# A change to a kernel

A Trainium2 kernel in Tile for eight cores. Each change is traced through the code before it is run; then its result is given, and at the end why.

## The inputs

From the reference program:

~~~python
D_MODEL = 1024
BATCH = 1
SEQ = 2048
DEPTH = 1
CHUNK = 64
Q_BLOCK = 2 * CHUNK
N_META = 16
HEAD_DIM = 64
SB_HEADS = 8
SB_WIDTH = SB_HEADS * HEAD_DIM
LRU_WIDTH = D_MODEL - SB_WIDTH
LRU_BLOCKS = 8
LRU_BLOCK_DIM = LRU_WIDTH // LRU_BLOCKS
LRU_C = 8.0
LRU_CONV = 4
D_FF = 2816
FFN_CONV = 3
IN_COLS = 3 * SB_WIDTH + 2 * LRU_WIDTH
EPS = 1e-6
kernel_name = "hymba_stickbreak_rglru_convffn"
_drawn_inputs = setup_float32
def setup_float32(seed: int = 0) -> dict:
    key = jax.random.key(0)
    ks = jax.random.split(key, 24)
    f32 = jnp.float32
    def nrm(k, shape, scale):
        return jax.random.normal(k, shape, f32) * scale
    a8 = jax.random.uniform(ks[12], (DEPTH, LRU_WIDTH), f32, 0.9, 0.999)
    a_base = a8 ** (1.0 / LRU_C)
    lru_lambda = jnp.log(a_base) - jnp.log1p(-a_base)
    return {
        "x": nrm(ks[0], (BATCH, SEQ, D_MODEL), 1.0),
        "meta_tokens": nrm(ks[1], (N_META, D_MODEL), 1.0),
        "norm1_g": 1.0 + nrm(ks[2], (DEPTH, D_MODEL), 0.01),
        "w_in": nrm(ks[3], (DEPTH, D_MODEL, IN_COLS), D_MODEL ** -0.5),
        "q_norm_g": 1.0 + nrm(ks[4], (DEPTH, HEAD_DIM), 0.01),
        "k_norm_g": 1.0 + nrm(ks[5], (DEPTH, HEAD_DIM), 0.01),
        "conv_w": nrm(ks[6], (DEPTH, LRU_CONV, LRU_WIDTH), LRU_CONV ** -0.5),
        "conv_b": nrm(ks[7], (DEPTH, LRU_WIDTH), 0.01),
        "w_rg_a": nrm(ks[8], (DEPTH, LRU_BLOCKS, LRU_BLOCK_DIM, LRU_BLOCK_DIM), LRU_BLOCK_DIM ** -0.5),
        "b_rg_a": nrm(ks[9], (DEPTH, LRU_WIDTH), 0.01),
        "w_rg_i": nrm(ks[10], (DEPTH, LRU_BLOCKS, LRU_BLOCK_DIM, LRU_BLOCK_DIM), LRU_BLOCK_DIM ** -0.5),
        "b_rg_i": nrm(ks[11], (DEPTH, LRU_WIDTH), 0.01),
        "lru_lambda": lru_lambda,
        "w_out": nrm(ks[13], (DEPTH, D_MODEL, D_MODEL), D_MODEL ** -0.5),
        "norm2_g": 1.0 + nrm(ks[14], (DEPTH, D_MODEL), 0.01),
        "w_ffn_in": nrm(ks[15], (DEPTH, D_MODEL, 2 * D_FF), D_MODEL ** -0.5),
        "ffn_conv_w": nrm(ks[16], (DEPTH, FFN_CONV, 2 * D_FF), FFN_CONV ** -0.5),
        "ffn_conv_b": nrm(ks[17], (DEPTH, 2 * D_FF), 0.01),
        "w_ffn_out": nrm(ks[18], (DEPTH, D_FF, D_MODEL), D_FF ** -0.5),
    }
def setup_float32(seed=0):
    import zlib
    import numpy as np
    out = dict(_drawn_inputs(seed))
    spreads = {}
    factors = {'norm1_g': 8.0,
     'q_norm_g': 51.186,
     'k_norm_g': 45.778,
     'b_rg_a': 47.665,
     'b_rg_i': 37.288,
     'norm2_g': 41.292,
     'ffn_conv_b': 40.565,
     'conv_b': 7.113}
    for name, (base, spread) in spreads.items():
        noise = np.random.default_rng([zlib.crc32(name.encode()), seed]).standard_normal(out[name].shape)
        drawn = base * np.exp(spread * noise) if base else spread * noise
        out[name] = __import__('jax').numpy.asarray(drawn.astype(out[name].dtype))
    for name, factor in factors.items():
        out[name] = (out[name] * factor).astype(out[name].dtype)
    return out
def setup_inputs():
    return {k: jnp.asarray(v).astype(jnp.bfloat16) for k, v in setup_float32(0).items()}
~~~

## The kernel

This version passes the check below.

~~~python
import heapq
import concourse.bass as bass
import concourse.tile as tile
from concourse import mybir
from concourse.libnrt import PhysicalAddress, get_dma_mask_from_physical, logical_to_physical_core_id
F32 = mybir.dt.float32
BF = mybir.dt.bfloat16
AF = mybir.ActivationFunctionType
OP = mybir.AluOpType
RG = [list(range(8))]
EPS = 1e-6
ALL = ("core_a", "core_b", "hbm")
NB = 17
FIRST = 1040
NFF = 22
def input_shard_spec():
    return {
        "conv_w": (None, None, ALL),
        "conv_b": (None, ALL),
        "w_rg_a": (None, ALL, None, None),
        "b_rg_a": (None, ALL),
        "w_rg_i": (None, ALL, None, None),
        "b_rg_i": (None, ALL),
        "lru_lambda": (None, ALL),
    }
class Bank:
    def __init__(self):
        self.t, self.eng = 0.0, None
class Slots:
    def __init__(self, tiles, banks=None):
        self.tiles = tiles
        self.free = list(range(len(tiles)))
        self.banks = banks or [None] * len(tiles)
class Op:
    def __init__(self, eng, dur, fn, deps, prio, lat, acq, n, use):
        self.eng, self.dur, self.fn, self.prio, self.lat, self.acq, self.n = eng, dur, fn, prio, lat, acq, n
        self.deps = [d for d in deps if d is not None]
        self.use = use
        self.succ = []
        self.rel = []
        self.tile = self.slot = None
        self.nrel = 0
        self.t0 = self.t1 = None
class Gate:
    def __init__(self, slots, op):
        self.slots, self.op = slots, op
class Sched:
    X = 0.11
    BIAS = 1.0
    WAIT = 1.2
    def __init__(self):
        self.ops = []
        self.marks = {}
    def add(self, eng, dur, fn, deps=(), prio=0, lat=0.0, acq=None, rel=(), use=()):
        o = Op(eng, dur, fn, deps, prio, lat, acq, len(self.ops), use)
        self.ops.append(o)
        for a in rel:
            if a is not None:
                a.nrel += 1
                o.rel.append(a)
        return o
    def flex(self, durs, fn, *args, **kw):
        o = self.add("*", durs, None, *args, **kw)
        o.fn = lambda: fn(o.eng)
        return o
    def at(self, t):
        return self.add(None, t, None)
    def run(self):
        for o in self.ops:
            o.left = len(o.deps)
            o.ready = 0.0
            for d in o.deps:
                d.succ.append(o)
        ev = []
        engs = {}
        cnt = [0]
        def push(t, kind, o):
            cnt[0] += 1
            heapq.heappush(ev, (t, cnt[0], kind, o))
        def avail(o, t):
            if o.eng is None:
                push(t + o.dur, "done", o)
                return
            for i, e in enumerate(o.dur if isinstance(o.dur, dict) else (o.eng,)):
                engs.setdefault(e, [0.0, [], e])
                heapq.heappush(engs[e][1], (o.prio, o.n, o))
        def backlog(o, e, t):
            if not isinstance(o.dur, dict):
                return True
            first = next(iter(o.dur))
            if e[2] == first:
                return True
            f = engs[first]
            w = max(0.0, f[0] - t)
            for _, _, q in f[1]:
                if q is not o and q.t0 is None and (q.prio, q.n) < (o.prio, o.n):
                    w += q.dur if not isinstance(q.dur, dict) else q.dur[first]
            return w + o.dur[first] > self.BIAS * o.dur[e[2]] + self.WAIT
        def take(o, e, t):
            bs = [b for b in (u.slot[0].banks[u.slot[1]] for u in o.use) if b]
            if any(b.eng != e and b.t > t + 1e-9 for b in bs):
                return False
            if o.acq is not None:
                for p in o.acq if isinstance(o.acq, (list, tuple)) else [o.acq]:
                    if isinstance(p, Gate):
                        if p.op.t1 is None or p.op.t1 > t:
                            continue
                        p = p.slots
                    ok = [i for i in p.free if not p.banks[i] or p.banks[i].eng == e or p.banks[i].t <= t + 1e-9]
                    if ok:
                        p.free.remove(ok[0])
                        o.slot = (p, ok[0])
                        o.tile = p.tiles[ok[0]]
                        if p.banks[ok[0]]:
                            bs.append(p.banks[ok[0]])
                        break
                else:
                    return False
            d = o.dur[e] if isinstance(o.dur, dict) else o.dur
            for b in bs:
                b.t, b.eng = max(b.t, t + d), e
            return True
        for o in self.ops:
            if not o.left:
                push(0.0, "avail", o)
        order = []
        while ev:
            t = ev[0][0]
            while ev and ev[0][0] <= t + 1e-9:
                _, _, kind, o = heapq.heappop(ev)
                if kind == "avail":
                    avail(o, t)
                elif kind == "done":
                    for a in o.rel:
                        a.nrel -= 1
                        if a.nrel == 0:
                            a.slot[0].free.append(a.slot[1])
                    for s in o.succ:
                        s.left -= 1
                        s.ready = max(s.ready, t + (0.05 if s.eng == o.eng else self.X) + o.lat)
                        if s.left == 0:
                            push(max(t, s.ready), "avail", s)
            for e in engs.values():
                if e[0] > t + 1e-9 or not e[1]:
                    continue
                skipped = []
                while e[1]:
                    x = heapq.heappop(e[1])
                    o = x[2]
                    if o.t0 is not None:
                        continue
                    if backlog(o, e, t) and take(o, e[2], t):
                        if isinstance(o.dur, dict):
                            o.eng, o.dur = e[2], o.dur[e[2]]
                        o.t0, o.t1 = t, t + o.dur
                        e[0] = o.t1
                        order.append(o)
                        push(o.t1, "done", o)
                        push(o.t1, "wake", None)
                        break
                    skipped.append(x)
                for x in skipped:
                    heapq.heappush(e[1], x)
        stuck = [o for o in self.ops if o.eng is not None and o.t0 is None]
        assert not stuck, f"{len(stuck)} operations were never started"
        return order
def pe_t(cols):
    return cols / 2050.0 + 0.03
def act_t(n, psum=True, ptr=0):
    return n / 1200.0 + (0.051 if psum else 0.093) + 0.093 * ptr
def dve_t(n, c=1.0):
    return n * c / 960.0 + 0.07
def pool_t(n):
    return n * 2.56 / 1200.0 + 0.13
def kernel(tc, ins, outs):
    nc = tc.nc
    out = outs[0]
    V, S, G, PE, Q = nc.vector, nc.scalar, nc.gpsimd, nc.tensor, nc.sync
    x, meta, w_in = ins["x"], ins["meta_tokens"], ins["w_in"]
    pid = nc.partition_id()
    pools = []
    def pool(name, bufs=1, space=None):
        cm = tc.tile_pool(name=name, bufs=bufs, **({"space": space} if space else {}))
        p = cm.__enter__()
        pools.append(cm)
        return p
    cst = pool("cst")
    ar = pool("ar")
    off = [0]
    def arena(shape, dt, name, bufs=1):
        n = 1
        for v in shape[1:]:
            n *= v
        n = (n * (4 if dt == F32 else 2) + 31) // 32 * 32
        o = off[0]
        off[0] += n * bufs
        if bufs == 1:
            return lambda: ar.tile(shape, dt, name=name, tag=name, bufs=1, offset=o)
        return lambda: [ar.tile(shape, dt, name=f"{name}{i}", tag=f"{name}{i}", bufs=1, offset=o + i * n)
                        for i in range(bufs)]
    a_xT = arena([128, 8, NB * 128], BF, "xT")
    a_wg = arena([128, 8, 320], BF, "wg")
    a_par_r = arena([44, 5, 128], BF, "par_r")
    a_gq_b = arena([128, 2, 64], BF, "gq_b")
    a_g1r = arena([8, 128], BF, "g1r")
    a_st = arena([128, 8], F32, "st", 4)
    a_rr = arena([128, 3], F32, "rr", 4)
    a_jg = arena([128, 128], BF, "jg")
    a_jk = arena([128, 128], BF, "jk")
    a_pk = arena([128, 6, 64], BF, "pk", 4)
    a_kn = arena([128, 64], F32, "kn", 4)
    size0 = off[0]
    off[0] = 0
    a_r, a_a, a_th, a_u = [arena([128, FIRST], F32, n) for n in ("r", "a", "th", "u")]
    a_xcb, a_ii, a_b, a_yb, a_gy, a_h = [arena([128, FIRST], BF, n) for n in ("xcb", "ii", "b", "yb", "gy", "h")]
    off[0] = 0
    a_hT = arena([128, 8, 130], F32, "hT")
    a_hb, a_sq, a_hn = [arena([128, 8, 130], BF, n) for n in ("hb", "sq", "hn")]
    a_r2 = arena([128, 130], F32, "r2")
    a_A = arena([128, NFF, 128], BF, "A")
    a_t0, a_t1 = [arena([128, 128], F32, n, 4) for n in ("t0", "t1")]
    a_sg, a_ug = [arena([128, 128], F32, n, 3) for n in ("sg", "ug")]
    a_fo = arena([128, 1024], BF, "fo")
    a_w2 = arena([128, 2, 512], BF, "w2", 11)
    off[0] = max(off[0], size0)
    evo = off[0]
    a_T = arena([128, 3, NB * 128], BF, "T")
    a_P = arena([128, 513], F32, "P", 4)
    off[0] = evo
    a_EV = arena([128, 8, 1024], BF, "EV")
    mmp = pool("mm", 1, bass.MemoryType.PSUM)
    def banks(n):
        return [Bank() for _ in range(n)]
    mm = Slots([mmp.tile([128, 512], F32, name=f"mm{i}") for i in range(3)], banks(3))
    zs = Slots([mmp.tile([128, 512], F32, name=f"z{i}") for i in range(2)], banks(2))
    WTt = [mmp.tile([128, 512], F32, name=f"WT{i}") for i in range(2)]
    wbanks = banks(2)
    wts = Slots([t[:].bitcast(BF) for t in WTt], wbanks)
    O4 = mmp.tile([128, 4, 64], F32, name="O4")
    os_ = Slots([O4[:, i, :] for i in range(4)], banks(1) * 4)
    wg = a_wg()
    xT = a_xT()
    g1r = a_g1r()
    lam = cst.tile([128, 1], BF, name="lam")
    with nc.allow_non_contiguous_dma(reason="small per-channel parameters"):
        for hf in range(2):
            G.dma_start(out=lam[64 * hf:64 * hf + 64, :], in_=ins["lru_lambda"][0:1, :].rearrange("o c -> c o"))
    G.dma_start(out=g1r[:], in_=ins["norm1_g"][0, :].rearrange("(k p) -> k p", p=128))
    for i in range(5):
        S.dma_start(out=wg[:, :, i * 64:(i + 1) * 64],
                    in_=w_in[0, :, bass.ds(pid * 64 + i * 512, 64)].rearrange("(k p) c -> p k c", p=128))
    V.memset(xT[:, :, 0:112], 0.0)
    Q.dma_start_transpose(out=xT[:, :, 112:128], in_=meta[:, :])
    w1 = cst.tile([128, 8, 5632], BF, name="w1")
    for a, b in ((0, 256), (256, 512), (512, 1024), (1024, 1536), (1536, 2048)):
        Q.dma_start_transpose(out=xT[:, :, 128 + a:128 + b], in_=x[0, a:b, :])
        if a >= 1024:
            k = (a - 1024) // 128
            Q.dma_start(out=w1[:, k:k + 4, 1792:2816], in_=x[0, a:b, :].rearrange("(b p) d -> p b d", p=128))
    gq_b = a_gq_b()
    G.dma_start(out=gq_b[:, 0, :], in_=ins["q_norm_g"][0:1, :].to_broadcast([128, 64]))
    G.dma_start(out=gq_b[:, 1, :], in_=ins["k_norm_g"][0:1, :].to_broadcast([128, 64]))
    ident = cst.tile([128, 128], BF, name="ident")
    G.memset(ident[:], 1.0)
    G.affine_select(out=ident[:], in_=ident[:], compare_op=OP.is_equal, fill=0.0, base=0,
                    pattern=[[-1, 128]], channel_multiplier=1)
    maskneg = cst.tile([128, 128], BF, name="maskneg")
    G.memset(maskneg[:], 0.0)
    G.affine_select(out=maskneg[:], in_=maskneg[:], compare_op=OP.is_gt, fill=-1e30, base=0,
                    pattern=[[-1, 128]], channel_multiplier=1)
    onesb = cst.tile([128, 128], BF, name="onesb")
    V.memset(onesb[:], 1.0)
    mhalf = cst.tile([128, 3], F32, name="mhalf")
    V.memset(mhalf[:], -0.5)
    identm = cst.tile([128, 128], BF, name="identm")
    V.tensor_scalar(out=identm[:], in0=ident[:], scalar1=1.0 / 1024, scalar2=None, op0=OP.mult)
    epsb = cst.tile([128, 1], F32, name="epsb")
    V.memset(epsb[:], EPS)
    par_r = a_par_r()
    V.memset(par_r[:], 0.0)
    lp_b = cst.tile([128, 8], BF, name="lp_b")
    wa_b = cst.tile([128, 2, 128], BF, name="wa_b")
    V.memset(wa_b[:], 0.0)
    with nc.allow_non_contiguous_dma(reason="small per-channel parameters"):
        G.dma_start(out=lp_b[0:64, 0:4], in_=ins["conv_w"][0].rearrange("t c -> c t"))
        for n, nm in enumerate(("conv_b", "b_rg_a", "b_rg_i")):
            G.dma_start(out=lp_b[0:64, 4 + n:5 + n], in_=ins[nm][0:1, :].rearrange("o c -> c o"))
        for n, nm in enumerate(("w_rg_a", "w_rg_i")):
            G.dma_start(out=wa_b[0:64, n, 0:64], in_=ins[nm][0, 0])
    for t in range(3):
        Q.dma_start(out=par_r[:, t, :], in_=ins["ffn_conv_w"][0, t, :].rearrange("(k p) -> k p", p=128))
    Q.dma_start(out=par_r[:, 3, :], in_=ins["ffn_conv_b"][0, :].rearrange("(k p) -> k p", p=128))
    Q.dma_start(out=par_r[0:8, 4, :], in_=ins["norm2_g"][0, :].rearrange("(k p) -> k p", p=128))
    wo = cst.tile([128, 8, 1024], BF, name="wo")
    pre = nc.dram_tensor("pre", [16, 2, 1024], BF)
    XH = cst.tile([128, 1024], BF, name="XH")
    XO = [cst.tile([128, 1024], BF, name=f"XO{h}") for h in range(2)]
    V.memset(XH[:], 0.0)
    Q.dma_start(out=pre[0, :, :], in_=meta[14:16, :])
    Q.dma_start(out=pre[1:16, :, :], in_=x[0].rearrange("(s p) d -> s p d", p=128)[0:15, 126:128, :])
    for hf in range(2):
        Q.dma_start(out=wo[hf * 64:hf * 64 + 64, :, :],
                    in_=ins["w_out"][0, hf * 512:hf * 512 + 512, :].rearrange("(r p) d -> p r d", p=64))
    for h in range(2):
        Q.dma_start(out=XH[2 * h:2 * h + 2, :], in_=pre[bass.ds(pid + 8 * h, 1), :, :].rearrange("o t d -> (o t) d"))
        Q.dma_start(out=XO[h][:], in_=x[0, bass.ds(pid * 128 + 1024 * h, 128), :])
    wf = ins["w_ffn_in"][0].rearrange("(k p) c -> p k c", p=128)
    def load_w1(q):
        c0, c1 = (0, 768, 1408, 2048)[q], (768, 1408, 2048, 2816)[q]
        for s in range(2):
            Q.dma_start(out=w1[:, :, s * 2816 + c0:s * 2816 + c1], in_=wf[:, :, s * 2816 + c0:s * 2816 + c1])
    sp8 = cst.tile([128, 3], F32, name="sp8")
    S.activation(out=sp8[:, 0:1], in_=lam[:], func=AF.Softplus, scale=-1.0)
    S.activation(out=sp8[:, 1:2], in_=sp8[:, 0:1], func=AF.Copy, scale=-8.0)
    S.activation(out=sp8[:, 2:3], in_=sp8[:, 0:1], func=AF.Copy, scale=-16.0)
    S.activation(out=sp8[:, 0:1], in_=sp8[:, 0:1], func=AF.Copy, scale=8.0)
    warm = cst.tile([128, 1], F32, name="warm")
    S.activation(out=warm[:], in_=sp8[:, 0:1], func=AF.Sigmoid)
    load_w1(0)
    load_w1(1)
    g1_ps = wts.tiles[0][:, 0:8]
    PE.transpose(g1_ps, g1r[:], ident[0:8, 0:8])
    g1 = cst.tile([128, 8], F32, name="g1")
    V.tensor_copy(out=g1[:], in_=g1_ps)
    gqk = cst.tile([128, 64], F32, name="gqk")
    V.tensor_tensor(out=gqk[:], in0=gq_b[:, 0, :], in1=gq_b[:, 1, :], op=OP.mult)
    for k in range(8):
        V.tensor_scalar(out=wg[:, k, :], in0=wg[:, k, :], scalar1=g1[:, k:k + 1], scalar2=None, op0=OP.mult)
    T = a_T()
    VV = cst.tile([128, NB, 64], BF, name="VV")
    SB = [cst.tile([128, 8, 130], BF, name=f"SB{h}") for h in range(2)]
    RV = [cst.tile([128, 8, 130], BF, name=f"RV{h}") for h in range(2)]
    BBt = [cst.tile([128, 513], F32, name=f"BB{i}") for i in range(3)]
    for t in BBt:
        V.memset(t[:, 512:513], 1.0)
    BBs = Slots(BBt)
    Ps = Slots(a_P())
    ws_ = Slots([cst.tile([128, 512], BF, name=f"wq{i}") for i in range(3)])
    wss = Slots([cst.tile([128, 4, 128], BF, name=f"wqs{i}") for i in range(3)])
    OBt = [cst.tile([128, 128], BF, name=f"OB{i}") for i in range(2)]
    for t in OBt:
        V.memset(t[:], 0.0)
    OBs = Slots(OBt)
    par = cst.tile([128, 5, 44], F32, name="par")
    lp = cst.tile([128, 8], F32, name="lp")
    dcv = cst.tile([128, 2, 4, 128], BF, name="dcv")
    dsh = cst.tile([128, 2, 128], BF, name="dsh")
    sc = Sched()
    ENG = {"DVE": V, "POOL": G}
    def copy(e, o, i):
        if e == "ACT":
            S.copy(out=o, in_=i)
        else:
            ENG[e].tensor_copy(out=o, in_=i)
    add, at, flex = sc.add, sc.at, sc.flex
    T_W = at(10.5)
    T_P = at(22.0)
    T_par = at(36.0)
    T_x = {b: at((10.5, 10.5, 10.5, 10.5, 10.5, 14.5, 14.5, 14.5, 14.5, 18.0, 18.0, 18.0, 18.0, 25.0, 25.0, 25.0,
                  25.0)[b]) for b in range(NB)}
    T_n = {b: at(21.5 if b < 13 else 28.5) for b in range(9, NB)}
    T_w1 = [at(45.5), at(53.0)]
    T_wo = at(36.0)
    def f_lp():
        V.tensor_copy(out=lp_b[64:128, 0:7], in_=lp_b[0:64, 0:7])
        V.tensor_copy(out=wa_b[64:128, :, 64:128], in_=wa_b[0:64, :, 0:64])
        V.tensor_copy(out=lp[:, 0:7], in_=lp_b[:, 0:7])
        V.memset(dcv[:], 0.0)
        V.memset(dsh[:], 0.0)
        for q in range(2):
            for k in range(4):
                V.tensor_scalar(out=dcv[0:64, q, k, 64 * q:64 * q + 64], in0=ident[0:64, 0:64], scalar1=lp[0:64, k:k + 1],
                                scalar2=None, op0=OP.mult)
            V.tensor_copy(out=dsh[64:128, q, 64 * q:64 * q + 64], in_=ident[64:128, 64:128])
    o_lp = add("DVE", 2.0, f_lp, [T_P], prio=180)
    o_sp = None
    o_pt = add("PE", 0.3, lambda: [PE.transpose(o_pt.tile[:, 44 * t:44 * t + 44], par_r[:, t, :], ident[0:44, 0:44])
                                   for t in range(5)], [T_par], prio=180, acq=wts)
    o_par = add("DVE", 0.3, lambda: V.tensor_copy(out=par[:], in_=o_pt.tile[:, 0:220].rearrange("p (t c) -> p t c", t=5)),
                [o_pt], prio=180, rel=[o_pt], use=[o_pt])
    sts, rrs, pks, kns = [Slots(a()) for a in (a_st, a_rr, a_pk, a_kn)]
    jg, jk = a_jg(), a_jk()
    jx = [RV[h][:].rearrange("p s c -> p (s c)")[:, 0:1024] for h in range(2)]
    def xn(b):
        return w1[:, b - 9, 1792:2816]
    done_T, done_V, sq_ops = {}, {}, []
    def stage_a(b):
        p = 100 + b
        bs = slice(b * 128, b * 128 + 128)
        def f_mm():
            gr = mmo.tile
            for k in range(8 if b <= 8 else 0):
                PE.matmul(gr[:, 0:128], lhsT=xT[:, k, bs], rhs=xT[:, k, bs], start=(k == 0), stop=(k == 7))
            for k in range(8):
                PE.matmul(gr[:, 128:448], lhsT=xT[:, k, bs], rhs=wg[:, k, :], start=(k == 0), stop=(k == 7))
        mmo = add("PE", pe_t(3584 if b <= 8 else 2560), f_mm, [T_W, T_x[b]], prio=p, acq=mm)
        def pp(a, e):
            return mmo.tile[:, 128 + a:128 + e]
        def f_ss(e):
            if b <= 8:
                V.scalar_tensor_tensor(out=jg[:], in0=mmo.tile[:, 0:128], scalar=1.0, in1=identm[:], op0=OP.mult,
                                       op1=OP.mult, accum_out=so.tile[:, 0:1])
            elif e == "ACT":
                S.activation(out=jx[0], in_=xn(b), func=AF.Square, scale=1.0 / 32, accum_out=so.tile[:, 0:1])
            else:
                V.scalar_tensor_tensor(out=jx[1], in0=xn(b), scalar=1.0 / 1024, in1=xn(b), op0=OP.mult,
                                       op1=OP.mult, accum_out=so.tile[:, 0:1])
        if b <= 8:
            so = flex({"DVE": dve_t(128)}, f_ss, [mmo], prio=p, acq=sts, use=[mmo])
        else:
            so = flex({"ACT": 1.05, "DVE": dve_t(1024)}, f_ss, [T_n[b]], prio=p - 1, acq=sts)
            sq_ops.append(so)
        so2 = add("DVE", 0.07, lambda: V.tensor_scalar(out=so.tile[:, 4:5], in0=so.tile[:, 0:1], scalar1=EPS,
                                                       scalar2=None, op0=OP.add), [so], prio=p)
        def f_sq():
            S.activation(out=jk[:, 0:64], in_=pp(0, 64), func=AF.Square, scale=0.125, accum_out=so.tile[:, 1:2])
            S.activation(out=jk[:, 64:128], in_=pp(64, 128), func=AF.Square, scale=0.125,
                         accum_out=so.tile[:, 2:3])
        sq = add("ACT", 0.4, f_sq, [so, mmo], prio=p, use=[mmo])
        s3 = add("DVE", 0.07, lambda: V.scalar_tensor_tensor(
            out=so.tile[:, 5:7], in0=so.tile[:, 4:5].to_broadcast([128, 2]), scalar=EPS, in1=so.tile[:, 1:3],
            op0=OP.mult, op1=OP.add), [so2, sq], prio=p)
        rr = add("POOL", 0.85, lambda: G.tensor_tensor(out=rr.tile[:], in0=so.tile[:, 4:7], in1=mhalf[:], op=OP.pow),
                 [s3], prio=p, acq=rrs, rel=[so])
        kn = add("DVE", dve_t(64) + 0.06, lambda: V.scalar_tensor_tensor(
            out=kn.tile[:], in0=pp(64, 128), scalar=rr.tile[:, 2:3], in1=gqk[:], op0=OP.mult, op1=OP.mult),
            [rr], prio=p, acq=kns, use=[mmo])
        kh = add("DVE", 0.1, lambda: V.tensor_copy(out=kh.tile[:, 0, :], in_=kn.tile[:]), [kn], prio=p, acq=pks)
        kl = add("POOL", 0.28, lambda: G.tensor_tensor(out=kh.tile[:, 1, :], in0=kn.tile[:], in1=kh.tile[:, 0, :],
                                                       op=OP.subtract), [kh], prio=p, rel=[kn])
        qo = add("ACT", 0.5, lambda: [
            S.activation(out=kh.tile[:, 2:4, :], in_=pp(0, 64).unsqueeze(1).to_broadcast([128, 2, 64]),
                         func=AF.Copy, scale=rr.tile[:, 1:2]),
            S.activation(out=kh.tile[:, 4:6, :], in_=pp(192, 320), func=AF.Copy, scale=rr.tile[:, 0:1])],
            [rr, kh], prio=p, use=[mmo])
        vo = add("DVE", dve_t(64) + 0.06, lambda: V.tensor_scalar(
            out=VV[:, b, :], in0=pp(128, 192), scalar1=rr.tile[:, 0:1], scalar2=None, op0=OP.mult), [rr], prio=p, use=[mmo])
        fin = add(None, 0.0, None, [qo, vo], rel=[mmo, rr])
        tp = add("PE", pe_t(384), lambda: [PE.transpose(tp.tile[:, i * 128:i * 128 + 128],
                                                        kh.tile[:, 2 * i:2 * i + 2, :], ident[:]) for i in range(3)],
                 [kl, qo], prio=p, acq=wts, rel=[kh])
        done_T[b] = flex({"ACT": act_t(384), "DVE": dve_t(384)},
                         lambda e: copy(e, T[:, :, bs], tp.tile[:, 0:384].rearrange("p (i c) -> p i c", i=3)), [tp], use=[tp], prio=p, rel=[tp])
        done_V[b] = vo
    sb_done = [[], []]
    last = {}
    def attention(j, p):
        chunks = []
        hi = j
        while hi >= 0:
            lo = max(0, hi - 3)
            chunks.append((lo, hi))
            hi = lo - 1
        prev = {"sc": None, "av": None, "o": None}
        for lo, hi in chunks:
            chunk(j, lo, hi, p, prev)
        o, av = prev["o"], prev["av"]
        ob = flex({"ACT": act_t(64), "DVE": dve_t(64)}, lambda e: copy(e, ob.tile[:, 0:64], o.tile), [av], prio=p, acq=OBs,
                  rel=[o], use=[o])
        ot = add("PE", pe_t(128), lambda: PE.transpose(ot.tile[:, 0:128], ob.tile[:], ident[:]), [ob], prio=p, acq=wts,
                 rel=[ob])
        def f_sb(e):
            if j > 0:
                copy(e, SB[(j - 1) // 8][0:64, (j - 1) % 8, 2:130], ot.tile[0:64, 0:128])
            if j < 16:
                copy(e, SB[j // 8][0:64, j % 8, 0:2], ot.tile[0:64, 126:128])
        sb = flex({"ACT": 0.3, "DVE": 0.3}, f_sb, [ot], prio=p, rel=[ot], use=[ot])
        sc.marks[f"att{j}"] = sb
        if j <= 8:
            sb_done[0].append(sb)
        sb_done[1].append(sb)
    def chunk(j, lo, hi, p, prev):
        nb = hi - lo + 1
        c0, c1 = lo * 128, (hi + 1) * 128
        s0 = 112 if (lo == 0 and j > 0) else c0
        n = c1 - s0
        f0 = 512 - n
        diag = hi == j
        def f_qk():
            z = qk.tile
            PE.matmul(z[:, 0:nb * 128], lhsT=T[:, 1, j * 128:j * 128 + 128], rhs=T[:, 0, c0:c1], start=True,
                      stop=not diag)
            if diag:
                PE.matmul(z[:, (nb - 1) * 128:nb * 128], lhsT=ident[:], rhs=maskneg[:], start=False, stop=True)
        qk = add("PE", pe_t(nb * 128 + (128 if diag else 0)), f_qk, [done_T[b] for b in range(lo, hi + 1)] + [done_T[j], last.get("qk")],
                 prio=p, acq=zs)
        sg = add("ACT", act_t(n), lambda: S.activation(out=sg.tile[:, f0:512], in_=qk.tile[:, s0 - c0:c1 - c0],
                                                       func=AF.Sigmoid, scale=-0.125), [qk, last.get("sg")], prio=p, acq=BBs, rel=[qk], use=[qk])
        psc = prev["sc"]
        def f_sc():
            B, P = sg.tile, so.tile
            V.tensor_tensor_scan(out=P[:, f0:513][:, ::-1], data0=B[:, f0:513][:, ::-1], data1=B[:, f0:513][:, ::-1],
                                 initial=(1.0 if psc is None else psc.tile[:, psc.f0:psc.f0 + 1]),
                                 op0=OP.mult, op1=OP.bypass)
        so = add("DVE", dve_t(n, 2) + 0.04, f_sc, [sg, psc, last.get("so")], prio=p, acq=Ps, rel=[sg, psc])
        so.f0 = f0
        last.update(qk=qk, sg=sg, so=so)
        def f_df(e):
            w = df.tile
            if s0 != c0:
                ENG[e].memset(w[:, 0:112], 0.0)
            ENG[e].tensor_tensor(out=w[:, s0 - c0:c1 - c0], in0=so.tile[:, f0 + 1:513], in1=so.tile[:, f0:512],
                            op=OP.subtract)
        df = flex({"POOL": pool_t(n) + 0.05, "DVE": dve_t(n) + 0.05}, f_df, [so], prio=p, acq=ws_, rel=[so])
        tr = add("PE", pe_t(nb * 128), lambda: [PE.transpose(tr.tile[:, i * 128:i * 128 + 128], df.tile[:, i * 128:(i + 1) * 128], ident[:])
                                                for i in range(nb)], [df], prio=p, acq=wts, rel=[df])
        cp = flex({"ACT": act_t(nb * 128), "DVE": dve_t(nb * 128)},
                  lambda e: copy(e, cp.tile[:, 0:nb, :],
                                 tr.tile[:, 0:nb * 128].rearrange("p (b t) -> p b t", t=128)), [tr], use=[tr], prio=p,
                 acq=wss, rel=[tr])
        first = prev["o"] is None
        def f_av():
            o = prev["o"].tile
            for i in reversed(range(nb)):
                PE.matmul(o, lhsT=cp.tile[:, i, :], rhs=VV[:, lo + i, :], start=(lo + i == j), stop=(lo + i == 0))
        av = add("PE", pe_t(nb * 64), f_av, [cp, last.get("av")] + [done_V[b] for b in range(lo, hi + 1)], prio=p,
                 acq=os_ if first else None, rel=[cp], use=[] if first else [prev["o"]])
        if first:
            prev["o"] = av
        prev["av"], prev["sc"] = av, so
        last["av"] = av
    def lru(p):
        yb, u, r, a, th, b, ii, xcb, gy, h = [f() for f in (a_yb, a_u, a_r, a_a, a_th, a_b, a_ii, a_xcb, a_gy, a_h)]
        dT = [done_T[b_] for b_ in range(NB)]
        gts, ys, us = [], [], []
        for c0, c1 in ((0, 512), (512, 1024), (1024, FIRST)):
            g, y, uu = lru_chunk(c0, c1, p, dT, xcb, r, ii, yb, u)
            gts += g
            ys.append(y)
            us.append(uu)
        def f_exp():
            S.activation(out=th[:], in_=r[:], func=AF.Tanh, scale=sp8[:, 0:1])
            S.activation(out=a[:], in_=r[:], func=AF.Exp, scale=sp8[:, 1:2])
            S.activation(out=r[:], in_=r[:], func=AF.Exp, scale=sp8[:, 2:3])
        ex = add("ACT", 3 * act_t(FIRST, False, 1) + 1.3, f_exp, gts + [o_sp], prio=p - 100)
        b2 = add("DVE", dve_t(FIRST), lambda: V.scalar_tensor_tensor(out=th[:], in0=r[:], scalar=1.0, in1=th[:],
                                                                     op0=OP.add, op1=OP.mult), [ex], prio=p - 100)
        sq = add("ACT", act_t(FIRST, False) + 2.6, lambda: S.activation(out=b[:], in_=th[:], func=AF.Sqrt), [b2],
                 prio=p - 100)
        ix = flex({"POOL": pool_t(FIRST), "DVE": dve_t(FIRST, 0.5)}, lambda e: ENG[e].tensor_tensor(
            out=ii[:], in0=ii[:], in1=xcb[:], op=OP.mult), gts, prio=p)
        ib = add("DVE", dve_t(FIRST, 0.5), lambda: V.tensor_tensor(out=ii[:], in0=ii[:], in1=b[:], op=OP.mult),
                 [ix, sq], prio=p - 100)
        s1 = add("DVE", dve_t(FIRST, 2), lambda: V.tensor_tensor_scan(
            out=h[0:64, :], data0=a[0:64, :], data1=ii[0:64, :], initial=0.0, op0=OP.mult, op1=OP.add),
            [ib], prio=p - 100)
        g2 = add("DVE", dve_t(FIRST), lambda: V.scalar_tensor_tensor(out=u[:], in0=u[:], scalar=1.0 / 0.044715,
                                                                     in1=yb[:], op0=OP.add, op1=OP.mult), ys + us, prio=p)
        g4 = add("ACT", act_t(FIRST, False), lambda: S.activation(out=gy[:], in_=u[:], func=AF.Sigmoid,
                                                                  scale=1.5957691216057308 * 0.044715), [g2], prio=p)
        g5 = flex({"POOL": pool_t(FIRST), "DVE": dve_t(FIRST, 0.5)}, lambda e: ENG[e].tensor_tensor(
            out=gy[:], in0=gy[:], in1=yb[:], op=OP.mult), [g4], prio=p)
        def f_s0():
            V.tensor_tensor(out=SB[0][64:128, :, 2:130], in0=gy[0:64, 16:1040].rearrange("p (s c) -> p s c", c=128),
                            in1=h[0:64, 16:1040].rearrange("p (s c) -> p s c", c=128), op=OP.mult)
            V.tensor_tensor(out=SB[0][64:128, 0, 0:2], in0=gy[0:64, 14:16], in1=h[0:64, 14:16], op=OP.mult)
            V.tensor_copy(out=SB[0][64:128, 1:8, 0:2], in_=SB[0][64:128, 0:7, 128:130])
        sb_done[0].append(add("DVE", dve_t(1024, 0.5) + 0.2, f_s0, [g5, s1], prio=p - 100))
        sc.marks.update(ex=ex, b2=b2, sq=sq, s1=s1, g5=g5, s0=sb_done[0][-1])
        hin = cst.tile([128, 1], BF, name="hin")
        hc = add("DVE", 0.07, lambda: V.tensor_copy(out=hin[64:128, :], in_=h[0:64, FIRST - 1:FIRST]), [s1],
                 prio=p + 100)
        s2 = add("DVE", dve_t(FIRST, 2), lambda: V.tensor_tensor_scan(
            out=h[64:128, :], data0=a[64:128, :], data1=ii[64:128, :], initial=hin[64:128, :], op0=OP.mult,
            op1=OP.add), [hc], prio=p + 100)
        def f_s1():
            V.tensor_tensor(out=SB[1][64:128, :, 2:130], in0=gy[64:128, 0:1024].rearrange("p (s c) -> p s c", c=128),
                            in1=h[64:128, 0:1024].rearrange("p (s c) -> p s c", c=128), op=OP.mult)
            V.tensor_copy(out=SB[1][64:128, 1:8, 0:2], in_=SB[1][64:128, 0:7, 128:130])
            V.tensor_copy(out=SB[1][64:128, 0, 0:2], in_=SB[0][64:128, 7, 128:130])
        s1d = add("DVE", dve_t(1024, 0.5) + 0.2, f_s1, [s2, g5, sb_done[0][-1]], prio=p + 100)
        sb_done[1].append(s1d)
        return s1d
    def lru_chunk(c0, c1, p, dT, xcb, r, ii, yb, u):
        n = c1 - c0
        nh = 2 if c0 < 1024 else 1
        def f_cv():
            for q in range(nh):
                for k in range(4):
                    PE.matmul(cv.tile[:, 0:n], lhsT=dcv[:, q, k, :],
                              rhs=T[:, 2, 109 + 1040 * q + c0 + k:109 + 1040 * q + c1 + k],
                              start=(q == 0 and k == 0), stop=(q == nh - 1 and k == 3))
        cv = add("PE", pe_t(4 * nh * n), f_cv, dT + [o_lp], prio=p, acq=mm)
        c1o = add("ACT", act_t(n, True, 1), lambda: S.activation(
            out=xcb[:, c0:c1], in_=cv.tile[:, 0:n], func=AF.Identity, bias=lp[:, 4:5]), [cv], prio=p, rel=[cv], use=[cv])
        res = []
        for i, dst in ((0, r), (1, ii)):
            res.append(lru_gate(i, dst, c0, n, p, c1o, xcb))
        yo = add("PE", pe_t(nh * n), lambda: [PE.matmul(
            yo.tile[:, 0:n], lhsT=dsh[:, q, :], rhs=T[:, 2, 112 + 1040 * q + c0:112 + 1040 * q + c1], start=(q == 0),
            stop=(q == nh - 1)) for q in range(nh)], dT + [o_lp], prio=p + 10, acq=mm)
        y1 = flex({"ACT": act_t(n), "DVE": dve_t(n)}, lambda e: copy(e, yb[:, c0:c1], yo.tile[:, 0:n]), [yo],
                  prio=p + 10, use=[yo])
        u1 = add("ACT", act_t(n), lambda: S.activation(out=u[:, c0:c1], in_=yo.tile[:, 0:n], func=AF.Square), [yo],
                 prio=p + 10, use=[yo])
        add(None, 0, None, [y1, u1], rel=[yo])
        sc.marks.setdefault("cv", cv)
        return res, y1, u1
    def lru_gate(i, dst, c0, n, p, c1o, xcb):
        gp = add("PE", pe_t(n), lambda: PE.matmul(gp.tile[:, 0:n], lhsT=wa_b[:, i, :], rhs=xcb[:, c0:c0 + n], start=True,
                                                  stop=True), [c1o], prio=p, acq=mm)
        return add("ACT", act_t(n, True, 1), lambda: S.activation(out=dst[:, c0:c0 + n], in_=gp.tile[:, 0:n],
                                                                  func=AF.Sigmoid, bias=lp[:, 5 + i:6 + i]), [gp],
                   prio=p, rel=[gp], use=[gp])
    cms = {}
    def f_enter(key, so):
        cm = tc.collective(replica_groups=RG, shared_outs=[so], sems=1)
        cms[key] = (cm, cm.__enter__())
    def f_send(key, dst, src, **kw):
        cm, cc = cms[key]
        (recv,) = cc.sems
        inc = cc.remote_dma_broadcast_einops(dst, src, remote_sem=recv, **kw)
        cc.wait_inc(recv, inc, acquire=[dst])
        cm.__exit__(None, None, None)
    def f_enter_out(h):
        cm = tc.collective(replica_groups=RG, shared_outs=[EV[:]], sems=2, stream=f"out{h}")
        cms[h] = (cm, cm.__enter__())
    def f_send_out(h, d, fo):
        cm, cc = cms[h]
        recv = cc.sems[d]
        ds_ = slice(d * 512, d * 512 + 512)
        for arm in tc.SwitchCoreId([mybir.EngineType.Pool]):
            rank = arm.logical % 8
            base = arm.logical - rank
            dst = logical_to_physical_core_id(base, arm.node_id_4)
            pa = PhysicalAddress.from_phys(dst, node_id=arm.node_id_4)
            cc.remote_dma(EV[:, rank, ds_], fo[:, ds_], remote_sem=recv, pid=pa.pnc, routing_id=pa.rid,
                          dma_engine_mask=get_dma_mask_from_physical(arm.pa.phys, dst))
            if rank == 0:
                n = sum(bin(get_dma_mask_from_physical(logical_to_physical_core_id(base + r, arm.node_id_4),
                                                       dst)).count("1") for r in range(8))
                cc.wait_inc(recv, n, acquire=[EV[:, :, ds_]])
        if d == 1:
            cm.__exit__(None, None, None)
    def ffn_tiles():
        d = {}
        d["hT"], d["hb"], d["sq"], d["hn"], d["r2"], d["A"], d["fo"] = a_hT(), a_hb(), a_sq(), a_hn(), a_r2(), a_A(), a_fo()
        for k, f in (("t0", a_t0), ("t1", a_t1), ("sg", a_sg), ("ug", a_ug), ("w2", a_w2)):
            d[k] = Slots(f())
        return d
    def ffn(h, p, arr, banks, D, prev):
        hT, hb, sq, hn, r2, A, fo = [D[k] for k in ("hT", "hb", "sq", "hn", "r2", "A", "fo")]
        sqs, hns, hbs = [], [], []
        def m_op(m):
            ms = slice(m * 128, (m + 1) * 128)
            def f():
                ps = o.tile
                for r in range(8):
                    if r == 7:
                        PE.matmul(ps[:, 0:2], lhsT=XH[:, ms], rhs=ident[:, 2 * h:2 * h + 2], start=False, stop=False)
                        PE.matmul(ps[:, 2:130], lhsT=XO[h][:, ms], rhs=ident[:], start=False, stop=False)
                    PE.matmul(ps[:, 0:130], lhsT=wo[:, r, ms], rhs=RV[h][:, r, :], start=(r == 0), stop=(r == 7))
            o = add("PE", pe_t(1200), f, [arr, T_wo], prio=p, acq=banks)
            cp = add("DVE", dve_t(130), lambda: V.tensor_copy(out=hT[:, m, :], in_=o.tile[:, 0:130]), [o] + prev["in"],
                     prio=p, use=[o])
            s = add("ACT", act_t(130), lambda: S.activation(out=sq[:, m, :], in_=o.tile[:, 0:130], func=AF.Square), [cp],
                    prio=p, rel=[o], use=[o])
            b = add("POOL", 0.3, lambda: G.tensor_copy(out=hb[:, m, :], in_=hT[:, m, :]), [cp] + prev["out"], prio=p)
            sqs.append(s)
            hbs.append(b)
            hns.append(cp)
        for m in range(8):
            m_op(m)
        ss = add("PE", pe_t(1040), lambda: [PE.matmul(ss.tile[:, 0:130], lhsT=onesb[:], rhs=sq[:, m, :], start=(m == 0),
                                                      stop=(m == 7)) for m in range(8)], sqs, prio=p, acq=banks)
        q1 = add("ACT", act_t(130) + 2.6, lambda: S.activation(out=r2[:], in_=ss.tile[:, 0:130], func=AF.Sqrt,
                                                               scale=1.0 / 1024, bias=epsb[:]), [ss], prio=p - 500,
                 rel=[ss], use=[ss])
        q2 = add("DVE", 1.2, lambda: V.reciprocal(out=r2[:], in_=r2[:]), [q1], prio=p - 500)
        hn_o = [add("DVE", dve_t(130) + 0.06, lambda m=m: V.scalar_tensor_tensor(
            out=hn[:, m, :], in0=hT[:, m, :], scalar=par[:, 4, m:m + 1], in1=r2[:], op0=OP.mult, op1=OP.mult),
            [q2, o_par] + prev["in"], prio=p) for m in range(8)]
        w2o, A_o, in_ops = {}, [], []
        def w2_op(d, q):
            o = add("SP", 0.75, lambda: Q.dma_start(
                out=o.tile[:], in_=ins["w_ffn_out"][0, q * 256:(q + 1) * 256, d * 512:(d + 1) * 512].rearrange(
                    "(i p) c -> p i c", p=128)), [arr if h == 0 else prev["w2go"]], prio=p + q + 11 * d, lat=2.3,
                acq=D["w2"])
            w2o[d, q] = o
        for d in range(2):
            for q in range(NFF // 2):
                w2_op(d, q)
        def cv_op(i, s):
            ch = s * NFF + i
            w1c = T_w1[0 if i < 6 else 1 if i < 11 else 2 if i < 16 else 3]
            o = add("PE", pe_t(1040), lambda: [PE.matmul(o.tile[:, 0:130], lhsT=w1[:, k, ch * 128:(ch + 1) * 128],
                                                         rhs=hn[:, k, :], start=(k == 0), stop=(k == 7))
                                               for k in range(8)], hn_o + [w1c], prio=p + 20 + i, acq=banks)
            in_ops.append(o)
            t0 = add("ACT", act_t(128, True, 2), lambda: S.activation(
                out=t0.tile[:], in_=o.tile[:, 2:130], func=AF.Identity, scale=par[:, 2, ch:ch + 1],
                bias=par[:, 3, ch:ch + 1]), [o], prio=p + 20 + i, acq=D["t0"], use=[o])
            def f1():
                V.scalar_tensor_tensor(out=t0.tile[:], in0=o.tile[:, 1:129], scalar=par[:, 1, ch:ch + 1], in1=t0.tile[:],
                                       op0=OP.mult, op1=OP.add)
                V.scalar_tensor_tensor(out=t1.tile[:], in0=o.tile[:, 0:128], scalar=par[:, 0, ch:ch + 1], in1=t0.tile[:],
                                       op0=OP.mult, op1=OP.add)
            t1 = add("DVE", 0.44, f1, [t0], prio=p + 20 + i, acq=D["t1"], rel=[o, t0], use=[o])
            return t1
        def pair(i):
            u, g = cv_op(i, 0), cv_op(i, 1)
            s = add("ACT", act_t(128, False), lambda: S.activation(out=s.tile[:], in_=g.tile[:], func=AF.Sigmoid), [g],
                    prio=p + 20 + i, acq=D["sg"])
            m = add("POOL", pool_t(128), lambda: G.tensor_tensor(out=m.tile[:], in0=u.tile[:], in1=g.tile[:],
                                                                 op=OP.mult), [u, g], prio=p + 20 + i, acq=D["ug"])
            add(None, 0, None, [m, s], rel=[u, g])
            A_o.append(flex({"POOL": pool_t(128), "DVE": dve_t(128)}, lambda e: ENG[e].tensor_tensor(
                out=A[:, i, :], in0=m.tile[:], in1=s.tile[:], op=OP.mult), [m, s] + prev["out"],
                           prio=p + 20 + i, rel=[m, s]))
        for i in range(NFF):
            pair(i)
        res = []
        def out_i(i, d, po):
            def f():
                ps = po[0].tile
                PE.matmul(ps[:], lhsT=A[:, i, :], rhs=w2o[d, i // 2].tile[:, i % 2, :], start=(i == 0),
                          stop=(i == NFF - 1))
                if i == 0:
                    for m in range(4):
                        PE.matmul(ps[:, m * 128:(m + 1) * 128], lhsT=hb[:, d * 4 + m, 2:130], rhs=ident[:],
                                  start=False, stop=False)
            o = add("PE", pe_t(512 + (512 if i == 0 else 0)), f, [A_o[i], w2o[d, i // 2], po[-1] if po else None] + hbs
                    + (in_ops[-4:] if i == 0 else []),
                    prio=p + 60 + i + 30 * d, acq=banks if i == 0 else None, rel=[w2o[d, i // 2]],
                    use=po[:1])
            po.append(o)
        pos = [[], []]
        for d in range(2):
            for i in range(NFF):
                out_i(i, d, pos[d])
        outs_ = [o for po in pos for o in po]
        for d in range(2):
            res.append(add("ACT", act_t(512), lambda d=d: S.copy(out=fo[:, d * 512:(d + 1) * 512], in_=pos[d][0].tile[:]),
                           [pos[d][-1]] + prev["sent"], prio=p - 500, rel=[pos[d][0]], use=pos[d][:1]))
        en = add("POOL", 0.3, lambda: f_enter_out(h), [prev["ev"], hn_o[-1]] + prev["arr1"], prio=p - 600)
        sd, dmas = [], []
        for d in range(2):
            sd.append(add("POOL", 0.3, lambda d=d: f_send_out(h, d, fo), [res[d], en] + sd[-1:], prio=p - 600, lat=2.7))
            ev = add(None, 0, None, [sd[d]])
            dmas.append(add("SP", 0.6, lambda d=d: Q.dma_start(
                out=out[0, 1024 * h:1024 * h + 1024, d * 512:d * 512 + 512].rearrange("(s p) c -> p s c", p=128),
                in_=EV[:, :, d * 512:d * 512 + 512]), [ev], prio=p + 99, lat=5.0))
        ev = add(None, 0, None, dmas)
        return {"in": in_ops, "out": outs_, "w2go": outs_[-1], "ev": ev, "sent": sd, "arr1": [], "sd": sd[1], "end": ev}
    for b in range(NB):
        stage_a(b)
    for q in (2, 3):
        T_w1.append(add("SP", 7.0, lambda q=q: load_w1(q), sq_ops + T_w1[1:2], prio=0, lat=2.0))
    for j in range(9):
        attention(j, 200 + 10 * j)
    lru(150)
    en0 = add("POOL", 0.3, lambda: f_enter("x0", RV[0][:]), [done_T[16]], prio=0)
    sd0 = add("POOL", 0.5, lambda: f_send("x0", RV[0][:], SB[0][:], rearrange="R p S c -> S p R c"), sb_done[0] + [en0],
              prio=0, lat=3.5)
    arr0 = add(None, 0, None, [sd0])
    for j in range(9, NB):
        attention(j, 200 + 10 * j)
    en1 = add("POOL", 0.3, lambda: f_enter("x1", RV[1][:]), [arr0], prio=0, lat=3.0)
    sd1 = add("POOL", 0.5, lambda: f_send("x1", RV[1][:], SB[1][:], rearrange="R p S c -> S p R c"), sb_done[1] + [en1],
              prio=0, lat=3.5)
    arr1 = add(None, 0, None, [sd1])
    D = ffn_tiles()
    EV = a_EV()
    o_ev = add("POOL", 3.6, lambda: G.memset(EV[:], 0.0), [last["sg"], last["so"], last["av"]], prio=5000)
    ga = [Gate(zs, last["sg"]), Gate(Slots(WTt, wbanks), last["av"])]
    st = ffn(0, 1000, arr0, [mm, ga[0]], D, {"in": [], "out": [], "sent": [], "arr1": [arr1], "ev": o_ev})
    st1 = ffn(1, 2000, arr1, [mm, zs, ga[1]], D, st)
    sc.marks.update({"A8": done_T[8], "A16": done_T[16], "x0": sd0, "x1": sd1, "o0": st["sd"], "o1": st1["sd"], "end": st1["end"]})
    order = sc.run()
    with tc.manual_schedule():
        for o in order:
            if o.fn is not None:
                o.fn()
    for cm in reversed(pools):
        cm.__exit__(None, None, None)
~~~

## The check

Each version is built for the chip and then run in the instruction-level simulator with its race detector on. The run must end, and the outputs must be finite and agree with the reference within bounds. A version can fail by a data race, a semaphore race, a deadlock, NaN or inf, wrong values, a read of memory that it has not written, or a refusal by the build. The simulator fills memory that was never written with NaN and refuses most reads of bytes that still belong to an earlier tile. Tile gives a tile its slot at its first write; tiles of one tag take their slots in the order in which the code first writes them, while other ready work may be reordered; a deadlock over slots is found when the kernel is built.

## Change 1, to the kernel above

~~~diff
--- before.py
+++ after.py
@@ -218,7 +218,7 @@
     a_hb, a_sq, a_hn = [arena([128, 8, 130], BF, n) for n in ("hb", "sq", "hn")]
     a_r2 = arena([128, 130], F32, "r2")
     a_A = arena([128, NFF, 128], BF, "A")
-    a_t0, a_t1 = [arena([128, 128], F32, n, 4) for n in ("t0", "t1")]
+    a_t0, a_t1 = [arena([128, 128], F32, n, 7) for n in ("t0", "t1")]
     a_sg, a_ug = [arena([128, 128], F32, n, 3) for n in ("sg", "ug")]
     a_fo = arena([128, 1024], BF, "fo")
     a_w2 = arena([128, 2, 512], BF, "w2", 11)
@@ -226,6 +226,14 @@
     evo = off[0]
     a_T = arena([128, 3, NB * 128], BF, "T")
     a_P = arena([128, 513], F32, "P", 4)
+    off[0] = evo
+    off[0] = evo + 8 * 1024 * 2
+    a_BB = arena([128, 513], F32, "BB", 3)
+    a_wq = arena([128, 512], BF, "wq", 3)
+    off[0] = evo + 8 * 1024 * 2
+    a_A1 = arena([128, NFF, 128], BF, "A1")
+    off[0] = max(off[0], evo + 8 * 1024 * 2 + 3 * 2080)
+    a_hb1 = arena([128, 8, 130], BF, "hb1")
     off[0] = evo
     a_EV = arena([128, 8, 1024], BF, "EV")
     mmp = pool("mm", 1, bass.MemoryType.PSUM)
@@ -330,12 +338,12 @@
     VV = cst.tile([128, NB, 64], BF, name="VV")
     SB = [cst.tile([128, 8, 130], BF, name=f"SB{h}") for h in range(2)]
     RV = [cst.tile([128, 8, 130], BF, name=f"RV{h}") for h in range(2)]
-    BBt = [cst.tile([128, 513], F32, name=f"BB{i}") for i in range(3)]
+    BBt = a_BB()
     for t in BBt:
         V.memset(t[:, 512:513], 1.0)
     BBs = Slots(BBt)
     Ps = Slots(a_P())
-    ws_ = Slots([cst.tile([128, 512], BF, name=f"wq{i}") for i in range(3)])
+    ws_ = Slots(a_wq())
     wss = Slots([cst.tile([128, 4, 128], BF, name=f"wqs{i}") for i in range(3)])
     OBt = [cst.tile([128, 128], BF, name=f"OB{i}") for i in range(2)]
     for t in OBt:
@@ -632,6 +640,8 @@
                 cc.wait_inc(recv, n, acquire=[EV[:, :, ds_]])
         if d == 1:
             cm.__exit__(None, None, None)
+    def late_tiles():
+        return {"A": a_A1(), "hb": a_hb1()}
     def ffn_tiles():
         d = {}
         d["hT"], d["hb"], d["sq"], d["hn"], d["r2"], d["A"], d["fo"] = a_hT(), a_hb(), a_sq(), a_hn(), a_r2(), a_A(), a_fo()
@@ -655,7 +665,7 @@
                      prio=p, use=[o])
             s = add("ACT", act_t(130), lambda: S.activation(out=sq[:, m, :], in_=o.tile[:, 0:130], func=AF.Square), [cp],
                     prio=p, rel=[o], use=[o])
-            b = add("POOL", 0.3, lambda: G.tensor_copy(out=hb[:, m, :], in_=hT[:, m, :]), [cp] + prev["out"], prio=p)
+            b = add("POOL", 0.3, lambda: G.tensor_copy(out=hb[:, m, :], in_=hT[:, m, :]), [cp], prio=p)
             sqs.append(s)
             hbs.append(b)
             hns.append(cp)
@@ -674,7 +684,7 @@
         def w2_op(d, q):
             o = add("SP", 0.75, lambda: Q.dma_start(
                 out=o.tile[:], in_=ins["w_ffn_out"][0, q * 256:(q + 1) * 256, d * 512:(d + 1) * 512].rearrange(
-                    "(i p) c -> p i c", p=128)), [arr if h == 0 else prev["w2go"]], prio=p + q + 11 * d, lat=2.3,
+                    "(i p) c -> p i c", p=128)), [arr if h == 0 else prev["w2go"]], prio=(p if h else PO) + q + 11 * d, lat=2.3,
                 acq=D["w2"])
             w2o[d, q] = o
         for d in range(2):
@@ -690,12 +700,12 @@
             t0 = add("ACT", act_t(128, True, 2), lambda: S.activation(
                 out=t0.tile[:], in_=o.tile[:, 2:130], func=AF.Identity, scale=par[:, 2, ch:ch + 1],
                 bias=par[:, 3, ch:ch + 1]), [o], prio=p + 20 + i, acq=D["t0"], use=[o])
-            def f1():
-                V.scalar_tensor_tensor(out=t0.tile[:], in0=o.tile[:, 1:129], scalar=par[:, 1, ch:ch + 1], in1=t0.tile[:],
-                                       op0=OP.mult, op1=OP.add)
-                V.scalar_tensor_tensor(out=t1.tile[:], in0=o.tile[:, 0:128], scalar=par[:, 0, ch:ch + 1], in1=t0.tile[:],
-                                       op0=OP.mult, op1=OP.add)
-            t1 = add("DVE", 0.44, f1, [t0], prio=p + 20 + i, acq=D["t1"], rel=[o, t0], use=[o])
+            t1a = add("DVE", dve_t(128) + 0.06, lambda: V.scalar_tensor_tensor(
+                out=t0.tile[:], in0=o.tile[:, 1:129], scalar=par[:, 1, ch:ch + 1], in1=t0.tile[:], op0=OP.mult,
+                op1=OP.add), [t0], prio=p + 20 + i, use=[o])
+            t1 = add("DVE", dve_t(128) + 0.06, lambda: V.scalar_tensor_tensor(
+                out=t1.tile[:], in0=o.tile[:, 0:128], scalar=par[:, 0, ch:ch + 1], in1=t0.tile[:], op0=OP.mult,
+                op1=OP.add), [t1a], prio=p + 20 + i, acq=D["t1"], rel=[o, t0], use=[o])
             return t1
         def pair(i):
             u, g = cv_op(i, 0), cv_op(i, 1)
@@ -705,7 +715,7 @@
                                                                  op=OP.mult), [u, g], prio=p + 20 + i, acq=D["ug"])
             add(None, 0, None, [m, s], rel=[u, g])
             A_o.append(flex({"POOL": pool_t(128), "DVE": dve_t(128)}, lambda e: ENG[e].tensor_tensor(
-                out=A[:, i, :], in0=m.tile[:], in1=s.tile[:], op=OP.mult), [m, s] + prev["out"],
+                out=A[:, i, :], in0=m.tile[:], in1=s.tile[:], op=OP.mult), [m, s],
                            prio=p + 20 + i, rel=[m, s]))
         for i in range(NFF):
             pair(i)
@@ -721,10 +731,11 @@
                                   start=False, stop=False)
             o = add("PE", pe_t(512 + (512 if i == 0 else 0)), f, [A_o[i], w2o[d, i // 2], po[-1] if po else None] + hbs
                     + (in_ops[-4:] if i == 0 else []),
-                    prio=p + 60 + i + 30 * d, acq=banks if i == 0 else None, rel=[w2o[d, i // 2]],
+                    prio=po_ + i + 30 * d, acq=banks if i == 0 else None, rel=[w2o[d, i // 2]],
                     use=po[:1])
             po.append(o)
         pos = [[], []]
+        po_ = p + 60 if h else PO
         for d in range(2):
             for i in range(NFF):
                 out_i(i, d, pos[d])
@@ -742,6 +753,7 @@
                 in_=EV[:, :, d * 512:d * 512 + 512]), [ev], prio=p + 99, lat=5.0))
         ev = add(None, 0, None, dmas)
         return {"in": in_ops, "out": outs_, "w2go": outs_[-1], "ev": ev, "sent": sd, "arr1": [], "sd": sd[1], "end": ev}
+    PO = 2100
     for b in range(NB):
         stage_a(b)
     for q in (2, 3):
@@ -761,9 +773,14 @@
     arr1 = add(None, 0, None, [sd1])
     D = ffn_tiles()
     EV = a_EV()
-    o_ev = add("POOL", 3.6, lambda: G.memset(EV[:], 0.0), [last["sg"], last["so"], last["av"]], prio=5000)
+    o_ev = [flex({"POOL": 0.55, "ACT": 0.95, "DVE": 0.34}, lambda e, r=r: (
+        S.activation(out=EV[:, r, :], in_=ident[:].unsqueeze(1).to_broadcast([128, 8, 128]), func=AF.Copy, scale=0.0)
+        if e == "ACT" else ENG[e].memset(EV[:, r, :], 0.0)), [last["sg"], last["so"], last["av"]], prio=900)
+            for r in range(8)]
+    o_ev = add(None, 0, None, o_ev)
     ga = [Gate(zs, last["sg"]), Gate(Slots(WTt, wbanks), last["av"])]
     st = ffn(0, 1000, arr0, [mm, ga[0]], D, {"in": [], "out": [], "sent": [], "arr1": [arr1], "ev": o_ev})
+    D.update(late_tiles())
     st1 = ffn(1, 2000, arr1, [mm, zs, ga[1]], D, st)
     sc.marks.update({"A8": done_T[8], "A16": done_T[16], "x0": sd0, "x1": sd1, "o0": st["sd"], "o1": st1["sd"], "end": st1["end"]})
     order = sc.run()
~~~

### Trace

1. Hunks in order.
- `a_t0, a_t1` grow from 4 to 7 tiles each, which moves `evo`.
- New arena entries: `a_BB` (3), `a_wq` (3), `a_A1`, `a_hb1`, after two resets of `off[0]`.
- `BBt = a_BB()` and `Slots(a_wq())` replace tiles of `cst`.
- `late_tiles` gives the second `ffn` its own `A` and `hb`; `prev["out"]` is dropped from the writers of `hb` and `A`.
- Priorities `PO` and `po_` for the first half's `w2` loads and output matmuls.
- `f1` is split into `t1a` and `t1`.
- The zeroing of `EV` is split over eight rows and three engines.

2. Arena offsets in bytes per partition. Third layout: `hT` 4160; `hb`, `sq`, `hn` 3 x 2080, to 10400; `r2` 544, to 10944; `A` 5632, to 16576; `t0`, `t1` 2 x 7 x 512 = 7168, to 23744; `sg`, `ug` 3072, to 26816; `fo` 2048, to 28864; `w2` 11 x 2048, to 51392. The first layout ends at 46592, so `evo` is 51392 (48320 before).

3. From `evo`: `T` is 3 x 2176 x 2 = 13056, at evo+0..13056. Each `P` tile is 2052 bytes rounded to 2080. So P0 is 13056..15136, P1 15136..17216, P2 17216..19296, P3 19296..21376.
Then `off[0] = evo + 8 * 1024 * 2` sets evo+16384, which lies before the end of `P`. BB0 is 16384..18464, BB1 18464..20544, BB2 20544..22624, and the `wq` tiles are 22624..25696.
So P1 shares bytes with BB0, P2 with BB0 and BB1, P3 with BB1 and BB2. In the earlier version `BB` lay in `cst`, away from `P`.

4. Question: are `BB` and `P` ever live together? The scan reads `B, P = sg.tile, so.tile`: `data0=B[:, f0:513]`, `out=P[:, f0:513]`. So each chunk holds one of each at once. `attention` makes ceil((j+1)/4) chunks: 4x1 + 4x2 + 4x3 + 4x4 + 5 = 45 in all. Three `BB` slots rotate, so each serves about fifteen chunks.
First trips: the free lists give BB0, BB1, BB2 and P0, P1, P2, P3 in order, and a freed index is appended at the end. The first scan reads BB0 and writes P0, with no clash. The second reads BB1 and writes P1, whose bytes 16384..17216 are BB0's. The third writes P2, over BB0 and BB1. Chunk 4 puts a sigmoid into BB0 again, and its scan reads it. The same goes on through a middle chunk to the 45th, so the two sets of lifetimes are interleaved.

5. Could the scheduler's own model keep them apart? `BBs` and `Ps` are separate `Slots` with no shared banks, and `take` knows nothing of bytes. Nothing in the printed code orders them; the model's `stuck` assertion sees no trouble either.

6. What follows for the tiles. `for t in BBt: V.memset(t[:, 512:513], 1.0)` writes all three before the scheduled part, so BB0, BB1 and BB2 own their bytes first. P1 gets its bytes at its first write, the second scan on VectorE. That write must wait until BB0 is released, after BB0's last access. BB0's later accesses include scans on VectorE that `manual_schedule` issues after this very scan. `manual_schedule` fixes the order in which VectorE issues, so a scan behind the blocked one cannot start. BB0 thus waits for later scans, and the blocked scan waits for BB0: a cycle over space, on any order that `sc.run()` gives, because each `BB` tile is reused to the end of attention. The third scan, P2 against BB0 and BB1, closes the same kind of cycle.

7. If the overlap were let through, would the values survive? Column 512 of BB0 sits at 18432, inside P2 (element 304). It is set to 1.0 once and never rewritten, though each reversed scan starts from it. P data would replace it, so the result would be wrong. There is no harmless reading.

8. The later overlays. `A1` is 16384..22016 over `P` and `BB`; `hb1` starts at max(22016, 22624) = 22624, over `wq`. Both are first written in the second half, after `arr1`, which needs all of `sb_done[1]`, hence every chunk's `av`. `EV` ends at 16384 and meets neither. These overlays alone close.

9. Space: the arena's extent goes from 48320 + 21376 = 69696 to 51392 + 25696 = 77088, up 7392. `cst` loses about 3 x 2052 + 3 x 1024 = 9228. The total falls against the passing code, so room is no issue.

10. `EV` zeroing on ScalarE: `func=AF.Copy, scale=0.0` on `ident`, whose entries are 0 and 1, gives 0. The input view [128, 8, 128] and output [128, 1024] have equal counts per partition; the passing `qo` likewise pairs a two-level output with a flat input. The memsets go to SBUF, legal for VectorE and GpSimd.

11. The split of `f1`: `t1a` depends on `t0`, and `t1` on `t1a`; `rel=[o, t0]` stays on the last reader. `dve_t(128) + 0.06` is only a model time. That closes.

12. Names and priorities: `PO = 2100` is bound before `ffn` is called and `po_` before `out_i`. The first half's matmuls may now run among the second's. They read the old `A` and `hb`, while `D.update(late_tiles())` comes after `ffn(0, ...)` has taken its own. The second half's `w2` loads still wait on `w2go`, and `fo` on `prev["sent"]`. No cycle appears there.

13. Weighing: the fault is `a_BB` placed at evo+16384 while `P` runs to evo+21376. It is certain and is met in the first chunks of attention. The expected form is a slot deadlock found when the kernel is built. Less likely, the overlap shows as a refused read of another tile's bytes, or as wrong values. The forecast is a deadlock.

Verdict before the run: it deadlocks (chance of passing: 4 in 100).

### Result

The version deadlocked.

~~~text
concourse.bass_interp.DeadlockException: Deadlock detected!
Tile P1_225 (needed by I-556, InstTensorScalarPtr from kernel.py::500) is waiting for a slot of tag 'P1' (without tag= or offset=, a tile's tag is its name) of pool 'ar' (bufs=1); live tiles on the bytes of that tag's free slots: BB0_218.
If tiles on the same bytes must be live at the same time, give one of them other bytes, for example with offset= or a larger ring window.
Core 0, ins I-557, InstTensorScalarPtr from kernel.py::409 deadlocked waiting for instruction I-556, InstTensorScalarPtr from kernel.py::500 to start in instruction I-557
Core 0, ins I-561, InstTensorScalarPtr from kernel.py::433 deadlocked waiting for instruction I-557, InstTensorScalarPtr from kernel.py::409 to start in instruction I-561
Core 0, ins I-562, InstActivation from kernel.py::424 deadlocked waiting for instruction I-557, InstTensorScalarPtr from kernel.py::409 to complete in instruction I-562
Core 0, ins I-563, InstActivation from kernel.py::425 deadlocked waiting for instruction I-557, InstTensorScalarPtr from kernel.py::409 to complete in instruction I-563
Core 0, ins I-563, InstActivation from kernel.py::425 deadlocked waiting for instruction I-562, InstActivation from kernel.py::424 to start in instruction I-563
Core 0, ins I-566, InstTensorScalarPtr from kernel.py::444 deadlocked waiting for instruction I-561, InstTensorScalarPtr from kernel.py::433 to start in instruction I-566
Core 0, ins I-568, InstTensorTensor from kernel.py::510 deadlocked waiting for instruction I-556, InstTensorScalarPtr from kernel.py::500 to complete in instruction I-568
Core 0, ins I-569, InstTensorCopy from kernel.py::436 deadlocked waiting for instruction I-561, InstTensorScalarPtr from kernel.py::433 to complete in instruction I-569
Core 0, ins I-569, InstTensorCopy from kernel.py::436 deadlocked waiting for instruction I-566, InstTensorScalarPtr from kernel.py::444 to start in instruction I-569
[cut]
~~~

## Trying a fix

Steps 3 and 6 found it: `P1_225`, needed by I-556, waits on live `BB0_218`. `BB` and `wq` must start after `P`, at evo+21376. That extends the arena 4992 bytes, so `dcv`, `dsh`, `wa_b` move into the bytes above `kn`, free until the `w2` loads.

~~~diff
--- before.py
+++ after.py
@@ -210,4 +210,7 @@
     a_pk = arena([128, 6, 64], BF, "pk", 4)
     a_kn = arena([128, 64], F32, "kn", 4)
+    a_dcv = arena([128, 2, 4, 128], BF, "dcv")
+    a_dsh = arena([128, 2, 128], BF, "dsh")
+    a_wa = arena([128, 2, 128], BF, "wa_b")
     size0 = off[0]
     off[0] = 0
@@ -227,6 +230,4 @@
     a_T = arena([128, 3, NB * 128], BF, "T")
     a_P = arena([128, 513], F32, "P", 4)
-    off[0] = evo
-    off[0] = evo + 8 * 1024 * 2
     a_BB = arena([128, 513], F32, "BB", 3)
     a_wq = arena([128, 512], BF, "wq", 3)
@@ -288,5 +289,5 @@
     V.memset(par_r[:], 0.0)
     lp_b = cst.tile([128, 8], BF, name="lp_b")
-    wa_b = cst.tile([128, 2, 128], BF, name="wa_b")
+    wa_b = a_wa()
     V.memset(wa_b[:], 0.0)
     with nc.allow_non_contiguous_dma(reason="small per-channel parameters"):
@@ -352,6 +353,6 @@
     par = cst.tile([128, 5, 44], F32, name="par")
     lp = cst.tile([128, 8], F32, name="lp")
-    dcv = cst.tile([128, 2, 4, 128], BF, name="dcv")
-    dsh = cst.tile([128, 2, 128], BF, name="dsh")
+    dcv = a_dcv()
+    dsh = a_dsh()
     sc = Sched()
     ENG = {"DVE": V, "POOL": G}
~~~

`T`, `P`, `BB` and `wq` become disjoint, up to evo+30688. `A1` and `hb1` overlay only attention tiles, whose last uses precede `arr1`. The moved tiles occupy 46592 to 49664, below `evo`; their last reads precede `arr0`, on which the `w2` loads wait. The arena needs 82080 bytes, while `cst` drops about 12384 against the passing kernel, so the total stays about equal. Remaining risks are that tight space and a second fault in the reordered tail. Chance of passing: 82 in 100.

The patched version passed the check.

The run confirms that the build orders the patched version and the check passes, though it was not run on a chip. The patch cures the fault: `BB` no longer shares bytes with `P`. `wq`, from evo+22624, never did; it moves only because it follows `BB`. It keeps every part of the change except the space saving, and ties `dcv`, `dsh` and `wa_b` to being finished before the `w2` loads. Whether the total would fit without moving those three was not tested.

## Why change 1 failed

The rule that decides the case is that tiles live at the same time need different bytes, and the message states it. A wait for space also closes a cycle when the release depends on work queued behind the waiting instruction. Here `manual_schedule`, which fixes the order in which VectorE issues, supplies that half. Before the change `BB` came from `cst`, away from `P`.

On a chip. The build stops while the instructions are being ordered, so no program exists and nothing reaches a chip.

The trace in hindsight. The forecast was right. Steps 3 to 6 decided it: the bytes of P1 against BB0, the interleaved reuse, and the order fixed by `manual_schedule`. The message names exactly that pair. The result confirms step 5, since `sc.run()` finished and the build itself stopped. The P2 clash in step 6 and the wrong values in step 7 are not run. The patched version keeps the `EV` zeroing, the split of `f1`, `late_tiles`, `PO` and the priorities, so its pass supports steps 10, 11 and 12 in the simulator, though no hunk was tested alone. It supports step 8 only in part: `A1` and `hb1` keep their offsets, but `BB` and `wq` have moved, so `hb1` now lies over BB0 and BB1 instead of `wq`.

To carry over. When an arena offset is wound back so that tiles share bytes, write out each byte range and check it against every tile still in use, not only the one the offset was sized for; two rotating sets that are live at the same time must not overlap.
